# A change to a kernel

A Trainium2 kernel in raw Bass. Each change is traced through the code before it is run; then its result is given, and at the end why.

## The inputs

From the reference program:

~~~python
D_MODEL = 1024
BATCH = 1
SEQ = 256
DEPTH = 1
DEC_BATCH = 1
DEC_SEQ = 256
PAST_LEN = 128
N_MOD = 6
D_SGU = D_MODEL
CHUNK = 128
SGU_HEADS = D_SGU // 128
SGU_HEAD_DIM = D_SGU // SGU_HEADS
D_POOL = D_MODEL
POOL_WINDOWS = (2, 4, 8, 16)
POOL_GROUPS = len(POOL_WINDOWS)
POOL_GROUP_DIM = D_POOL // POOL_GROUPS
N_BRANCH = 2
D_IN = 2 * D_SGU + D_POOL + N_BRANCH * D_MODEL
N_GROUPS = 4
EXPERTS_PER_GROUP = 8
N_EXPERTS = N_GROUPS * EXPERTS_PER_GROUP
TOP_K = 2
D_EXPERT = D_MODEL // 2
EXPERT_BLOCK = 128
ALPHA = (2.0 * DEPTH) ** 0.25
BETA = (8.0 * DEPTH) ** -0.25
LN_EPS = 1e-5
kernel_name = "hybrid_sgu_pool_hmoe_encoder"
_drawn_inputs = setup_inputs
def setup_inputs(seed: int = 0) -> dict:
    key = jax.random.key(seed)
    ks = jax.random.split(key, 32)
    def nrm(k, shape, scale):
        return jax.random.normal(k, shape, jnp.float32) * scale
    L, D = DEPTH, D_MODEL
    return {
        "x_prompt": nrm(ks[0], (BATCH, SEQ, D), 1.0),
        "x_sample": nrm(ks[1], (DEC_BATCH, DEC_SEQ, D), 1.0),
        "c_prompt": nrm(ks[2], (BATCH, D), 1.0),
        "c_sample": nrm(ks[3], (DEC_BATCH, D), 1.0),
        "w_mod": nrm(ks[4], (L, D, N_MOD * D), 0.5 * D ** -0.5),
        "b_mod": nrm(ks[5], (L, N_MOD * D), 0.01),
        "w_in": nrm(ks[6], (L, D, D_IN), D ** -0.5),
        "b_in": nrm(ks[7], (L, D_IN), 0.01),
        "w_spatial": nrm(ks[8], (L, SGU_HEADS, CHUNK, CHUNK), CHUNK ** -0.5),
        "b_spatial": 1.0 + nrm(ks[9], (L, SGU_HEADS, CHUNK), 0.1),
        "sgu_g": 1.0 + nrm(ks[10], (L, D_SGU), 0.05),
        "sgu_b": nrm(ks[11], (L, D_SGU), 0.01),
        "w_pool": nrm(ks[12], (L, POOL_GROUPS, POOL_GROUP_DIM, POOL_GROUP_DIM), POOL_GROUP_DIM ** -0.5),
        "pool_scale": 1.0 + nrm(ks[13], (L, D_POOL), 0.05),
        "w_branch_a": nrm(ks[14], (L, D_SGU, D), D_SGU ** -0.5),
        "w_branch_b": nrm(ks[15], (L, D_POOL, D), D_POOL ** -0.5),
        "w_out": nrm(ks[16], (L, D, D), BETA * D ** -0.5),
        "ln1_g": 1.0 + nrm(ks[17], (L, D), 0.05),
        "ln1_b": nrm(ks[18], (L, D), 0.01),
        "w_router_group": nrm(ks[19], (L, D, N_GROUPS), D ** -0.5),
        "b_router_group": nrm(ks[20], (L, N_GROUPS), 0.01),
        "w_router_expert": nrm(ks[21], (L, D, N_EXPERTS), D ** -0.5),
        "b_router_expert": nrm(ks[22], (L, N_EXPERTS), 0.01),
        "w_exp_gate": nrm(ks[23], (L, N_EXPERTS, D, D_EXPERT), D ** -0.5),
        "w_exp_up": nrm(ks[24], (L, N_EXPERTS, D, D_EXPERT), D ** -0.5),
        "w_exp_down": nrm(ks[25], (L, N_EXPERTS, D_EXPERT, D), BETA * D_EXPERT ** -0.5),
        "ln2_g": 1.0 + nrm(ks[26], (L, D), 0.05),
        "ln2_b": nrm(ks[27], (L, D), 0.01),
    }
def setup_inputs(seed=0):
    import zlib
    import numpy as np
    out = dict(_drawn_inputs(seed))
    spreads = {}
    factors = {'b_mod': 8.0,
     'b_in': 8.0,
     'b_spatial': 8.0,
     'sgu_g': 22.994,
     'sgu_b': 64.0,
     'pool_scale': 8.0,
     'ln1_b': 5.219,
     'b_router_group': 57.491,
     'b_router_expert': 51.264,
     'ln2_b': 6.241}
    for name, (base, spread) in spreads.items():
        noise = np.random.default_rng([zlib.crc32(name.encode()), seed]).standard_normal(out[name].shape)
        drawn = base * np.exp(spread * noise) if base else spread * noise
        out[name] = __import__('jax').numpy.asarray(drawn.astype(out[name].dtype))
    for name, factor in factors.items():
        out[name] = (out[name] * factor).astype(out[name].dtype)
    return out
~~~

## The kernel

This version passes the check below. Parts that the changes do not touch are left out, as marked.

~~~python
import concourse.bass as bass
from concourse import mybir
from contextlib import ExitStack, contextmanager
D = 1024
REQ = 2
SEQ = 256
TOK = REQ * SEQ
KC = D // 128
TILES = TOK // 128
HALF = 64
D_IN = 5 * D
NEXP = 32
NGRP = 4
EPG = NEXP // NGRP
DE = D // 2
FC = DE // 128
CAP = 64
ASSIGN = 2 * TOK
FURTHER = ASSIGN // CAP
LAST_ROW = (NEXP + FURTHER) * CAP
ROUNDS = NEXP + FURTHER + 8
WINDOWS = (2, 4, 8, 16)
ALPHA = 2.0 ** 0.25
EPS = 1e-5
BIG = -3.0e38
C_ID, C_LT, C_ONE, C_SEL, C_EDGE, C_IOTA, C_END = 0, 128, 256, 384, 512, 576, 608
SEG_V, SEG_P, SEG_GB, SEG_WB, SEG_U, SEG_GA, SEG_WA, SEG_WO = range(8)
NBLK = 64
def hybrid_encoder(nc, x_prompt, x_sample, c_prompt, c_sample, w_mod, b_mod, w_in, b_in, w_spatial,
# ... lines 30 to 33 left out
    ALU, ACT, AX = mybir.AluOpType, mybir.ActivationFunctionType, mybir.AxisListType
    packed_x = nc.dram_tensor("packed_x", (ASSIGN + 8 * CAP, D), f32).ap()
    round_y = nc.dram_tensor("round_y", (ROUNDS * CAP, D), f32).ap()
    ctx = ExitStack()
    with ctx:
        base = (nc.sbuf_base + 63) // 64 * 64
        def at(name, shape, dt, off):
            return nc.alloc_sbuf_tensor_at(name, shape, dt, offset=base + off)
        def sem(name):
            return ctx.enter_context(nc.semaphore(name))
        K = 1024
        SLOT = 48 * K
# ... lines 46 to 71 left out
        cst = at("cst", [128, C_END], f32, S0)
# ... lines 73 to 87 left out
        T0 = S0 + 9728
# ... lines 89 to 91 left out
        PADW = SEQ + 16
# ... lines 93 to 101 left out
        h2 = at("h2", [128, TILES, D], f32, T0 + 8192)
        h2_t = [at(f"h2_t{i}", [128, KC, 128], f32, T0 + 24576 + 4096 * i) for i in range(2)]
        wr = at("wr", [128, KC, NGRP + NEXP], f32, T0 + 33280)
        Q0 = T0 + 34432
        br_bc = at("br_bc", [128, NGRP + NEXP], f32, Q0)
        lg = at("lg", [128, TILES, NGRP + NEXP], f32, Q0 + 160)
        onehot = at("onehot", [128, 2, TILES, NEXP], f32, Q0 + 736)
        st8 = at("st8", [128, TILES, KC, 6], f32, Q0 + 736)
        both = at("both", [128, TILES + 1, NEXP], bf16, Q0 + 1760)
        place = at("place", [128, TILES, NEXP], f32, T0)
        seltmp = at("seltmp", [128, TILES, NGRP, EPG], f32, Q0 + 2272)
        q = [at(f"q{i}", [128, TILES, EPG], f32, Q0 + 2784 + 128 * i) for i in range(7)]
        q1 = at("q1", [128, 16, TILES], f32, Q0 + 3680)
        prod = at("prod", [128, TILES, NEXP], f32, T0 + 1024)
        rounds = at("rounds", [128, 5, NEXP], f32, T0 + 1536)
        before_m = at("before_m", [128, 2, 128], bf16, T0 + 512)
        assert Q0 + 3936 + base <= nc.sbuf_usable_end
        xrows = [at(f"xrows{i}", [CAP, D], f32, T0 + 4096 * i) for i in range(3)]
        x_t = [at(f"x_t{i}", [128, KC, CAP], f32, T0 + 12288 + 2048 * i) for i in range(3)]
        sg = at("sg", [CAP, DE], f32, T0 + 18432)
        hid = at("hid", [CAP, DE], f32, T0 + 20480)
        hid_t = at("hid_t", [128, FC, CAP], f32, T0 + 22528)
        yout = [at(f"yout{i}", [128, 512], f32, o) for i, o in enumerate((T0 + 23552, S0 + 3584, S0 + 5632))]
        xrows_x = at("xrows_x", [CAP, D], f32, T0 + 25600)
        x_t_x = at("x_t_x", [128, KC, CAP], f32, T0 + 29696)
        sg_x = at("sg_x", [CAP, DE], f32, T0 + 31744)
        hid_x = at("hid_x", [CAP, DE], f32, T0 + 33792)
        hid_t_x = at("hid_t_x", [128, FC, CAP], f32, T0 + 35840)
        yout_x = at("yout_x", [128, 512], f32, T0 + 36864)
        B = [ctx.enter_context(nc.psum_tensor(f"bank{i}", [128, 512], f32)) for i in range(8)]
        Z = B[0:2]
        TR = B[2:4]
        MX = B[4:6]
        MOD = B[6]
        COL = B[7]
        ident = cst[:, C_ID:C_ID + 128]
        ones = cst[:, C_ONE:C_ONE + 128]
# ... lines 139 to 153 left out
        s_scat = sem("s_scat")
# ... lines 155 to 192 left out
        dve_tr = sem("dve_tr")
        dve_d = sem("dve_d")
        dve_dlo = sem("dve_dlo")
        dve_wplo = sem("dve_wplo")
        dve_plo = sem("dve_plo")
        dve_vln = sem("dve_vln")
        dve_a = sem("dve_a")
        dve_alo = sem("dve_alo")
        dve_m = sem("dve_m")
        dve_mlo = sem("dve_mlo")
        dve_h2 = sem("dve_h2")
        dve_rt = sem("dve_rt")
        pool_pad = sem("pool_pad")
        pool_c = sem("pool_c")
        pool_win = sem("pool_win")
        e_gu = [sem(f"e_gu{s}") for s in range(3)]
        e_dn = [sem(f"e_dn{s}") for s in range(3)]
        e_x = [sem(f"e_x{s}") for s in range(3)]
        y_st = [sem(f"y_st{s}") for s in range(3)]
        x_st = sem("x_st")
        x_first = sem("x_first")
        x_x = sem("x_x")
        m_sem = {n: sem("e_" + n) for n in ("xtr", "xt", "gum", "silu", "hid", "htr", "ht", "ym", "yo")}
        x_sem = {n: sem("x_" + n) for n in ("xtr", "xt", "gum", "silu", "hid", "htr", "ht", "ym", "yo")}
        f_g = [sem(f"f_g{i}") for i in range(TILES)]
# ... lines 218 to 228 left out
        class Chain:
            def __init__(self, e, s):
                self.e, self.s, self.base, self.n = e, s, 0, 0
            def did(self, ins):
                ins.then_inc(self.s, 1)
                self.n += 1
            def sync(self):
                self.e.wait_ge(self.s, self.base + self.n)
            @contextmanager
            def loop(self, trips, per):
                start = self.base + self.n
                with self.e.Fori(0, trips) as t:
                    self.base, self.n = start + t * per, 0
                    yield t
                    assert self.n == per, (self.n, per)
                self.base, self.n = start + trips * per, 0
        def win_cols(seg, unit):
            first = {SEG_U: 0, SEG_V: D, SEG_P: 2 * D, SEG_GA: 3 * D, SEG_GB: 4 * D}[seg] + 512 * unit
            return w_in[0, :, first:first + 512]
        def unit_source(u):
            seg, half = u // 2, u % 2
            if seg in (SEG_WB, SEG_WA, SEG_WO):
                w = {SEG_WB: w_branch_b, SEG_WA: w_branch_a, SEG_WO: w_out}[seg]
                src = w[0, :, 512 * half:512 * half + 512]
            else:
                src = win_cols(seg, half)
            return src.rearrange("(k p) n -> p k n", p=128)
        def mod_source(m):
            r, kc = m // KC, m % KC
            return w_mod[0, kc * 128:kc * 128 + 128, r * 2048:r * 2048 + 2048].rearrange("p (j n) -> p j n", j=4)
        def gate_src(w, e):
            return w[0, bass.ds(e, 1), :, :].rearrange("a (p k) n -> p (a k) n", p=128)
        @block.sync
        def _(sp):
            def load_unit(u):
                if u >= 2:
                    sp.wait_ge(dve_wlo, 4 * (u - 1))
                sp.dma_start(raw[:, u % 2, :, :], unit_source(u)).then_inc(s_w[u % 2], 16)
            def load_mod(m):
                if m - 10 >= 0:
                    sp.wait_ge(pe_mod, m - 1)
                sp.dma_start(modraw[:, m % 2, :, :], mod_source(m)).then_inc(s_m[m % 2], 16)
            sp.dma_start(cst[:, :], consts).then_inc(s_param, 16)
            sp.dma_start(prow[0:40, :], b_in[0, :].rearrange("(a n) -> a n", n=128)).then_inc(s_param, 16)
            sp.dma_start(prow[40:48, :], pool_scale[0, :].rearrange("(a n) -> a n", n=128)).then_inc(s_param, 16)
# ... lines 274 to 292 left out
            def load_gate_up(e, s):
                sp.dma_start(gate_w[s][:, :, :], gate_src(w_exp_gate, e)).then_inc(e_gu[s], 16)
                sp.dma_start(up_w[s][:, :, :], gate_src(w_exp_up, e)).then_inc(e_gu[s], 16)
            def load_down(e, s):
                sp.dma_start(down_w[s][:, :, :], gate_src(w_exp_down, e)).then_inc(e_dn[s], 16)
            def load_expert(e, s):
                load_gate_up(e, s)
                load_down(e, s)
# ... lines 301 to 307 left out
            def load_rows(e, s, off):
                half = CAP // 2
                if isinstance(e, int) and e < 3:
                    sp.dma_start(xrows[s][:, :], packed_x[bass.ds(off, CAP), :]).then_inc(e_x[s], 16)
                    return
                is_few = sp.value_load(few[0:1, bass.ds(e, 1)], min_val=0, max_val=1)
                with sp.If(is_few > 0):
                    sp.dma_start(xrows[s][0:half, :], packed_x[bass.ds(off, half), :]).then_inc(e_x[s], 16)
                with sp.If(is_few < 1):
                    sp.dma_start(xrows[s][:, :], packed_x[bass.ds(off, CAP), :]).then_inc(e_x[s], 16)
            def offset(e):
                return sp.value_load(tab[0:1, 0, bass.ds(e, 1)], min_val=0, max_val=ASSIGN)
            def next_expert(e, s):
                done = sp.value_load(tab[0:1, 2, bass.ds(e - 2, 1)], min_val=0, max_val=16)
                sp.wait_ge(m_sem["gum"], e - 2)
                sp.sem_inc(sp_go, 1)
                sp.wait_ge(x_sem["gum"], done + 1)
                sp.sem_inc(sp_go, 1)
                load_rows(e, s, offset(e))
                load_gate_up(e, s)
                sp.wait_ge(m_sem["ym"], e - 2)
                sp.sem_inc(sp_go, 1)
                sp.wait_ge(x_sem["ym"], done + 1)
                sp.sem_inc(sp_go, 1)
                load_down(e, s)
                load_further_rows(e)
            def load_further_rows(e):
                more = sp.value_load(tab[0:1, 1, bass.ds(e, 1)], min_val=0, max_val=7)
                first = sp.value_load(tab[0:1, 2, bass.ds(e, 1)], min_val=0, max_val=FURTHER)
                with sp.If(more > 0):
                    sp.wait_ge(x_sem["xtr"], first + 1)
                    sp.sem_inc(sp_go, 1)
                    sp.dma_start(xrows_x[:, :], packed_x[bass.ds(sp.snap(offset(e) + CAP), CAP), :]).then_inc(x_first, 16)
            sp.wait_ge(s_scat, 16 * 8)
            sp.wait_ge(x_st, 16)
            sp.wait_ge(dve_rt, 3)
            for e in range(3):
                load_rows(e, e, offset(e))
            for e in range(3):
                load_further_rows(e)
            with sp.Fori(0, 9) as t:
                for k in range(3):
                    next_expert(3 + 3 * t + k, k)
            next_expert(30, 0)
            next_expert(31, 1)
        @block.gpsimd
        def _(pool):
            ch = Chain(pool, pool_c)
            pool.dma_start(ws_raw[:, :, :], w_spatial[0, :, :, :].rearrange("h p q -> p h q")).then_inc(s_ws, 16)
            for j in range(4):
                for r in range(REQ):
                    pool.dma_start(modrow[32 * j + r:32 * j + r + 1, :, :],
                                   b_mod[0:1, :].rearrange("a (g j n) -> a g j n", g=3, j=4)[:, :, j, :]).then_inc(s_bmod, 16)
# ... lines 361 to 374 left out
            for n in range(8):
# ... lines 376 to 399 left out
                part, c, width = edges[-1]
                pool.tensor_tensor(part, part, cst[:, c:c + width], ALU.mult).then_inc(pool_win, 1)
            pool.wait_ge(dve_d, 8)
            pool.dma_start(sgu_bc[:, 0, :], sgu_g[0, :].partition_broadcast(128)).then_inc(s_sgu, 16)
# ... lines 404 to 420 left out
            for j in range(2):
                for i in range(TILES):
                    pool.indirect_dma_start(packed_x[0:ASSIGN, :], bass.IndirectOffsetOnAxis(pos[:, j, i:i + 1], 0),
                                            h2[:, i, :], None, bounds_check=ASSIGN - 1, oob_is_err=False).then_inc(s_scat, 16)
            pool.wait_ge(dve_rt, 3)
            def store(y, turn, done, rows):
                row = turn * CAP
                pool.dma_start(round_y[bass.ds(row, rows), 0:512], y[0:rows, :]).then_inc(done, 16)
                pool.dma_start(round_y[bass.ds(row, rows), 512:1024], y[64:64 + rows, :]).then_inc(done, 16)
            def expert(e, s):
                off = pool.value_load(tab[0:1, 0, bass.ds(e, 1)], min_val=0, max_val=ASSIGN)
                more = pool.value_load(tab[0:1, 1, bass.ds(e, 1)], min_val=0, max_val=7)
                first = pool.value_load(tab[0:1, 2, bass.ds(e, 1)], min_val=0, max_val=FURTHER)
                def load_further(r):
                    pool.wait_ge(x_sem["xtr"], first + r + 1)
                    pool.sem_inc(pool_go, 1)
                    pool.dma_start(xrows_x[:, :], packed_x[bass.ds(pool.snap(off + (r + 1) * CAP), CAP), :]).then_inc(x_x, 16)
                def store_further(r):
                    turn = pool.snap(e + 1 + first + r)
                    pool.wait_ge(x_sem["yo"], first + r + 2)
                    pool.sem_inc(pool_go, 1)
                    store(yout_x, turn, x_st, CAP)
                turn = pool.snap(first + e)
                pool.wait_ge(m_sem["yo"], e + 1)
                pool.sem_inc(pool_go, 1)
                is_few = pool.value_load(few[0:1, bass.ds(e, 1)], min_val=0, max_val=1)
                with pool.If(is_few > 0):
                    store(yout[s], turn, y_st[s], CAP // 2)
                with pool.If(is_few < 1):
                    store(yout[s], turn, y_st[s], CAP)
                with pool.If(more > 1):
                    with pool.Fori(0, more - 1) as r:
                        load_further(r + 1)
                        store_further(r)
                with pool.If(more > 0):
                    store_further(more - 1)
# ... lines 457 to 485 left out
        def _(pe):
            def mm(out, lhsT, rhs, start=True, stop=True):
                return pe.matmul(out, lhsT, rhs, start=start, stop=stop, skip_group_check=True)
# ... lines 489 to 494 left out
            def mod_unit(src, kc):
                for j in range(4):
                    x = mm(MOD[32 * j:32 * j + 2, :], silu_c[:, :, kc], src[:, j, :], start=(kc == 0), stop=(kc == KC - 1))
                x.then_inc(pe_mod, 1)
            def mod_cols(g, j):
                if j:
                    pe.wait_ge(pe_modcol, 4 * g + j)
                for k in range(4):
                    c = 4 * j + k
                    x = mm(COL[:, 2 * c:2 * c + 2], modrow[32 * j:32 * j + 2, g, 128 * k:128 * k + 128],
                           ident[32 * j:32 * j + 2, 32 * j:32 * j + 2])
                x.then_inc(pe_modcol, 1)
            def mod_units0(first, last):
                for m in range(first, last):
                    pe.wait_ge(s_m0[m % 4], 16 * (m // 4 + 1))
                    mod_unit(modraw0[:, m % 4, :, :], m)
# ... lines 511 to 537 left out
            def transposes(k, zs, trs):
                pe.wait_ge(act_z, zs)
                if trs is not None:
                    pe.wait_ge(dve_tr, trs)
                for c in range(TILES):
                    x = pe.transpose(TR[k][:, 128 * c:128 * c + 128], g32[k][:, 128 * c:128 * c + 128], ident)
                x.then_inc(pe_tr, 1)
# ... lines 545 to 631 left out
            def broadcast(vec, banks):
                for c in range(2):
                    ch_id = 2 * vec + c
                    g, j = ch_id // 4, ch_id % 4
                    x = mm(banks[c][:, :], cst[32 * j:32 * j + 2, C_SEL:C_SEL + 128], modrow[32 * j:32 * j + 2, g, :])
                x.then_inc(pe_bc, 1)
# ... lines 638 to 642 left out
            def h2_transposes(i):
                pe.wait_ge(dve_h2, i + 1)
                for hb in range(2):
                    if i:
                        pe.wait_ge(act_rt, 2 * i - 1 + hb)
                    for k in range(4):
                        kc = 4 * hb + k
                        x = pe.transpose(TR[hb][:, 128 * k:128 * k + 128], h2[:, i, 128 * kc:128 * kc + 128], ident)
                    x.then_inc(pe_rt, 1)
# ... lines 652 to 661 left out
            def count(first, last, lhsT, src, start=False, stop=False):
                w = last - first + 1
                return mm(B[1][:, NEXP * first:NEXP * (last + 1)], lhsT,
                          both[:, src:src + w, :].rearrange("p i n -> p (i n)"), start=start, stop=stop)
# ... lines 666 to 669 left out
            x.then_inc(pe_lg, 1)
            def x_transposes(rows, bank, s):
                pe.sem_inc(pe_go, 1)
                view = rows[:, :].rearrange("c (p k) -> c k p", k=KC)
                for kc in range(KC):
                    x = pe.transpose(bank[:, CAP * kc:CAP * kc + CAP], view[:, kc, :], ident[0:CAP, 0:CAP])
                x.then_inc(s["xtr"], 1)
            def gate_up(xt, s, bank, sm):
                for kc in range(KC):
                    mm(bank[0:CAP, :], xt[:, kc, :], gate_w[s][:, kc, :], start=(kc == 0), stop=(kc == KC - 1))
                    x = mm(bank[CAP:128, :], xt[:, kc, :], up_w[s][:, kc, :], start=(kc == 0), stop=(kc == KC - 1))
                x.then_inc(sm["gum"], 1)
            def h_transposes(hd, bank, sm):
                pe.sem_inc(pe_go, 1)
                view = hd[:, :].rearrange("c (p f) -> c f p", f=FC)
                for fc in range(FC):
                    x = pe.transpose(bank[:, CAP * fc:CAP * fc + CAP], view[:, fc, :], ident[0:CAP, 0:CAP])
                x.then_inc(sm["htr"], 1)
            def down(ht, s, bank, sm):
                for fc in range(FC):
                    mm(bank[0:CAP, :], ht[:, fc, :], down_w[s][:, fc, 0:512], start=(fc == 0), stop=(fc == FC - 1))
                    x = mm(bank[CAP:128, :], ht[:, fc, :], down_w[s][:, fc, 512:1024], start=(fc == 0), stop=(fc == FC - 1))
                x.then_inc(sm["ym"], 1)
            def expert(e, s, turn, last=False):
                pe.wait_ge(e_gu[s], 32 * (turn + 1))
                pe.wait_ge(m_sem["xt"], e + 1)
                gate_up(x_t[s], s, B[0], m_sem)
                if not last:
                    n = (s + 1) % 3
                    pe.wait_ge(e_x[n], 16 * (turn + 1 + (1 if n == 0 else 0)))
                    x_transposes(xrows[n], B[2], m_sem)
                pe.wait_ge(m_sem["hid"], e + 1)
                h_transposes(hid, B[3], m_sem)
                pe.wait_ge(m_sem["ht"], e + 1)
                pe.wait_ge(e_dn[s], 16 * (turn + 1))
                if not (isinstance(e, int) and e == 0):
                    pe.wait_ge(m_sem["yo"], e)
                down(hid_t, s, B[1], m_sem)
                more = pe.value_load(tab[0:1, 1, bass.ds(e, 1)], min_val=0, max_val=7)
                first = pe.value_load(tab[0:1, 2, bass.ds(e, 1)], min_val=0, max_val=16)
                def further_round(turns):
                    pe.wait_ge(x_sem["yo"], turns + 1)
                    x_transposes(xrows_x, B[6], x_sem)
                    pe.wait_ge(x_sem["xt"], turns + 1)
                    gate_up(x_t_x, s, B[4], x_sem)
                    pe.wait_ge(x_sem["hid"], turns + 1)
                    h_transposes(hid_x, B[7], x_sem)
                    pe.wait_ge(x_sem["ht"], turns + 1)
                    down(hid_t_x, s, B[5], x_sem)
                with pe.If(more > 0):
                    having = pe.value_load(tab[0:1, 3, bass.ds(e, 1)], min_val=0, max_val=FURTHER)
                    others = pe.value_load(tab[0:1, 4, bass.ds(e, 1)], min_val=0, max_val=FURTHER)
                    pe.wait_ge(x_first, 16 * (having + 1))
                    pe.sem_inc(pe_go, 1)
                    further_round(first)
                    with pe.If(more > 1):
                        with pe.Fori(1, more) as r:
                            pe.wait_ge(x_x, 16 * (others + r))
                            pe.sem_inc(pe_go, 1)
                            further_round(pe.snap(first + r))
            pe.sem_inc(x_sem["xtr"], 1)
            pe.sem_inc(x_sem["ym"], 1)
            pe.sem_inc(x_sem["gum"], 1)
            pe.wait_ge(dve_rt, 3)
            pe.wait_ge(s_scat, 16 * 8)
            for _ in range(6):
                mm(B[1][:, :], ident, cst[:, 0:512])
            pe.wait_ge(e_x[0], 16)
            x_transposes(xrows[0], B[2], m_sem)
            for k in range(3):
                expert(k, k, 0)
            with pe.Fori(1, 10) as t:
                for k in range(3):
                    expert(3 * t + k, k, t)
            expert(30, 0, 10)
            expert(31, 1, 10, last=True)
            broadcast(5, (B[0], B[2]))
        @block.scalar
        def _(act):
            def copy(out, in_, scale=1.0):
                return act.activation(out, in_, ACT.Copy, scale=scale)
            def split_hi(b):
                u = b // 4
                act.wait_ge(s_w[u % 2], 16 * (u // 2 + 1))
                if b >= 2:
                    act.wait_ge(pe_blk, b - 1)
                copy(w_hi[b % 2][:, :, :], raw[:, u % 2, :, 128 * (b % 4):128 * (b % 4) + 128]).then_inc(act_whi, 1)
            act.wait_ge(dve_pro, 1)
            act.activation(silu_c[:, :, :].rearrange("p r k -> p (r k)"), COL[:, 48:64], ACT.Silu).then_inc(act_pro, 1)
# ... lines 759 to 761 left out
            for i in range(TILES):
                act.wait_ge(pe_xt, i + 1)
                for hb in range(2):
                    src = B[2 * (i % 2) + hb][:, :].rearrange("p (k r n) -> p k r n", k=4, r=REQ)
                    copy(n_view[:, 4 * hb:4 * hb + 4, :, i, :], src).then_inc(act_nt, 1)
            split_hi(0)
            act.wait_ge(dve_aff, 1)
# ... lines 769 to 773 left out
            split_hi(1)
            def run(seg, n, evac=None):
                b = 8 * seg + n
                if evac:
                    act.wait_ge(pe_blk, b + 1)
                    evac(n, n % 2, b)
                if b + 2 < NBLK:
                    split_hi(b + 2)
            def ev_v(n, i, b):
                if b >= 2:
                    act.wait_ge(pe_tr, b - 1)
                act.activation(g32[i][:, :], Z[i][:, :], ACT.Gelu_apprx_tanh, bias=pcol[:, 8 + n:9 + n]).then_inc(act_z, 1)
            for n in range(8):
                run(SEG_V, n, ev_v)
            def d_high(n):
                act.wait_ge(dve_d, n + 1)
                if n >= 2:
                    act.wait_ge(pe_pool, 2 * (n // 2))
                copy(d_hi[:, n % 2, :], d32[n % 2][:, :]).then_inc(act_dhi, 1)
            def pool_w_high(g):
                act.wait_ge(s_wp, 16)
                if g:
                    act.wait_ge(pe_pool, 2 * g)
                copy(wp_hi[:, :, :], wp_raw[:, g, :, :]).then_inc(act_wphi, 1)
            def pool_evac(g):
                for o in range(2):
                    act.wait_ge(pe_pool, 2 * g + o + 1)
                    if g:
                        act.wait_ge(dve_plo, 2 * g + o - 1)
                    act.activation(g32[o][:, :], MX[o][:, :], ACT.Copy,
                                   scale=pcol[:, 40 + 2 * g + o:41 + 2 * g + o]).then_inc(act_pt, 1)
                    act.wait_ge(act_pt, 2 * g + o + 1)
                    copy(a_hi[:, 2 * g + o, :], g32[o][:, :]).then_inc(act_phi, 1)
            def ev_p(n, i, b):
                if n >= 2:
                    act.wait_ge(dve_d, n - 1)
                else:
                    act.wait_ge(pool_pad, 2)
                    act.wait_ge(x_st, 16)
                act.activation(zpad[i][:, :, 8:8 + SEQ], Z[i][:, :].rearrange("p (r s) -> p r s", r=REQ),
                               ACT.Identity, bias=pcol[:, 16 + n:17 + n]).then_inc(act_z, 1)
            def pool_steps(n):
                if n:
                    d_high(n - 1)
                if n == 1:
                    pool_w_high(0)
                if n >= 4 and n % 2 == 0:
                    if n == 4:
                        act.wait_ge(dve_tr, 8)
                    pool_evac(n // 2 - 2)
                    if n < 10:
                        pool_w_high(n // 2 - 1)
# ... lines 826 to 828 left out
            def sigmoid(dst, col):
                def ev(n, i, b):
                    act.activation(dst[:, n, :], Z[i][:, :], ACT.Sigmoid, bias=pcol[:, col + n:col + n + 1]).then_inc(act_z, 1)
                return ev
# ... lines 833 to 845 left out
            def a_high(n):
                act.wait_ge(dve_a, n + 1)
                copy(a_hi[:, n, :], d32[n % 2][:, :]).then_inc(act_ahi, 1)
            def ev_u(n, i, b):
                if n >= 2:
                    act.wait_ge(dve_a, n - 1)
                act.activation(g32[i][:, :], Z[i][:, :], ACT.Gelu_apprx_tanh, bias=pcol[:, n:n + 1]).then_inc(act_z, 1)
# ... lines 853 to 861 left out
            for n in range(8):
                run(SEG_WA, n)
                act.wait_ge(dve_m, n + 1)
                copy(h_hi[:, n, :], d32[n % 2][:, :]).then_inc(act_mhi, 1)
            def ev_o(n, i, b):
                act.wait_ge(pe_tr, 8 + n - 1)
                for r in range(REQ):
                    x = act.activation(g32[i][:, :].rearrange("p (i r n) -> p i r n", i=TILES, r=REQ)[:, :, r, :],
                                       Z[i][:, SEQ * r:SEQ * r + SEQ].rearrange("p (i n) -> p i n", i=TILES), ACT.Copy,
                                       scale=mod_t[:, 2, n, r:r + 1])
                x.then_inc(act_z, 1)
# ... lines 873 to 877 left out
            def root2(i):
                act.wait_ge(dve_st, 4 + i)
                act.activation(rs[:, 6, i:i + 1], rs[:, 5, i:i + 1], ACT.Sqrt).then_inc(act_sq, 1)
            root2(0)
            for i in range(TILES):
                if i + 1 < TILES:
                    root2(i + 1)
                for hb in range(2):
                    act.wait_ge(pe_rt, 2 * i + hb + 1)
                    if i >= 2:
                        act.wait_ge(pe_lg, i - 1)
                    copy(h2_t[i % 2][:, 4 * hb:4 * hb + 4, :], TR[hb][:, :].rearrange("p (k n) -> p k n", k=4)).then_inc(act_rt, 1)
            act.wait_ge(dve_st, 8)
            act.activation(q1[:, 2:6, :].rearrange("p k i -> p (k i)"), q1[:, 6:10, :].rearrange("p k i -> p (k i)"), ACT.Exp).then_inc(act_rt, 1)
            act.wait_ge(dve_st, 9)
            act.activation(q1[:, 12, :], q1[:, 11, :], ACT.Exp).then_inc(act_rt, 1)
            act.wait_ge(dve_h2, TILES)
            copy(res[:, :, :], res[:, :, :], scale=ALPHA).then_inc(act_res, 1)
            def round_(sm, banks, sgb, ht, y, n, ones, stored, count):
                act.wait_ge(sm["gum"], n + ones + 1)
                act.activation(sgb[:, :], banks[0][0:CAP, :], ACT.Silu).then_inc(sm["silu"], 1)
                act.wait_ge(sm["htr"], n + 1)
                copy(ht[:, :, :].rearrange("p f c -> p (f c)"), banks[2][:, 0:FC * CAP]).then_inc(sm["ht"], 1)
                act.wait_ge(sm["ym"], n + ones + 1)
                if count is not None:
                    act.wait_ge(stored, count)
                copy(y[:, :], banks[1][:, :]).then_inc(sm["yo"], 1)
            act.sem_inc(x_sem["yo"], 1)
            act.wait_ge(dve_rt, 3)
            def expert(e, s, turn):
                round_(m_sem, (B[0], B[1], B[3]), sg, hid_t, yout[s], e, 0, y_st[s],
                       None if isinstance(turn, int) and turn == 0 else 32 * turn)
                more = act.value_load(tab[0:1, 1, bass.ds(e, 1)], min_val=0, max_val=7)
                first = act.value_load(tab[0:1, 2, bass.ds(e, 1)], min_val=0, max_val=FURTHER)
                with act.If(more > 0):
                    with act.Fori(0, more) as r:
                        turns = act.snap(first + r)
                        round_(x_sem, (B[4], B[5], B[7]), sg_x, hid_t_x, yout_x, turns, 1, x_st, 32 * turns + 16)
            for k in range(3):
                expert(k, k, 0)
            with act.Fori(1, 10) as t:
                for k in range(3):
# ... lines 920 to 922 left out
            def root(k):
                act.wait_ge(dve_st, 10 + k)
                act.activation(rs[:, 1, 2 * k:2 * k + 2], rs[:, 0, 2 * k:2 * k + 2], ACT.Sqrt).then_inc(act_sq, 1)
            for i in range(TILES):
# ... lines 927 to 930 left out
                else:
                    copy(y_first[i][:, :], y_first[i][:, :], scale=route_w[:, 0, i:i + 1]).then_inc(f_w, 1)
            root(0)
            for i in range(2):
# ... lines 935 to 944 left out
        def _(dve):
            ch = Chain(dve, dve_c)
            def link(ins):
                ch.did(ins)
                ch.sync()
            sq = [0]
            def rstd(first, w):
                c = slice(first, first + w)
                ch.sync()
                dve.tensor_scalar(rs[:, 0, c], mv[:, c, 1], EPS, None, ALU.add).then_inc(dve_st, 1)
                sq[0] += 1
                dve.wait_ge(act_sq, sq[0])
                link(dve.reciprocal(rs[:, 2, c], rs[:, 1, c]))
                link(dve.tensor_tensor(rs[:, 3, c], rs[:, 2, c], rs[:, 2, c], ALU.mult))
                link(dve.tensor_tensor(rs[:, 3, c], rs[:, 3, c], rs[:, 0, c], ALU.mult))
                link(dve.tensor_scalar(rs[:, 3, c], rs[:, 3, c], -0.5, 1.5, ALU.mult, ALU.add))
                link(dve.tensor_tensor(rs[:, 2, c], rs[:, 2, c], rs[:, 3, c], ALU.mult))
            def stats(src, i):
                for hb in range(2):
                    ch.did(dve.bn_stats(st[:, i, hb, :], src[:, 512 * hb:512 * hb + 512]))
                ch.sync()
                ch.did(dve.bn_aggr(mv[:, i, :], st[:, i, :, :].rearrange("p a b -> p (a b)")))
# ... lines 967 to 980 left out
            def mod_rows(g, done):
                dve.wait_ge(pe_mod, 8 * (g + 1))
                for j in range(4):
                    rows = modrow[32 * j:32 * j + 2, g, :]
                    x = dve.tensor_tensor(rows, MOD[32 * j:32 * j + 2, :], rows, ALU.add)
                    if g == 0 or j == 3:
                        x.then_inc(done, 1)
            def mod_cols(g, tiles):
                n = 8 * tiles
                dve.wait_ge(pe_modcol, 4 * g + tiles)
                dve.tensor_copy(mod_t[:, 2 * g:2 * g + tiles // 2, :, :].rearrange("p v k r -> p (v k r)"), COL[:, 0:n]).then_inc(dve_col, 1)
            def split_lo(b):
                u = b // 4
                par = b % 2
                dve.wait_ge(act_whi, b + 1)
                dve.tensor_tensor(w_lo[par][:, :, :], raw[:, u % 2, :, 128 * (b % 4):128 * (b % 4) + 128],
                                  w_hi[par][:, :, :].bitcast(f32), ALU.subtract).then_inc(dve_wlo, 1)
# ... lines 998 to 1005 left out
            def h_low(kc):
                dve.tensor_tensor(h_lo[:, kc, :], n_t[:, kc, :], h_hi[:, kc, :].bitcast(f32), ALU.subtract).then_inc(dve_hlo, 1)
# ... lines 1008 to 1019 left out
            def v_rows(n):
                dve.wait_ge(pe_tr, n + 1)
                dve.tensor_copy(v_nat[:, :, 128 * n:128 * n + 128],
                                TR[n % 2][:, :].rearrange("p (c n) -> p c n", c=TILES)).then_inc(dve_tr, 1)
# ... lines 1024 to 1028 left out
            def centred(n):
                g = n // 2
                w = WINDOWS[g]
                dve.wait_ge(pool_win, n + 1)
                dve.wait_ge(act_z, 8 + n + 1)
                if n >= 2:
                    dve.wait_ge(dve_dlo, n - 1)
                dve.scalar_tensor_tensor(out=d32[n % 2][:, :].rearrange("p (r s) -> p r s", r=REQ),
                                         in0=wsum[(g + 1) % 2][:, :, 8 - w // 2:8 - w // 2 + SEQ], scalar=1.0 / w,
                                         in1=zpad[n % 2][:, :, 8:8 + SEQ], op0=ALU.mult, op1=ALU.subtract).then_inc(dve_d, 1)
            def d_low(n):
                dve.wait_ge(act_dhi, n + 1)
                dve.tensor_tensor(d_lo[:, n % 2, :], d32[n % 2][:, :], d_hi[:, n % 2, :].bitcast(f32), ALU.subtract).then_inc(dve_dlo, 1)
            def pool_w_low(g):
                dve.wait_ge(act_wphi, g + 1)
                dve.tensor_tensor(wp_lo[:, :, :], wp_raw[:, g, :, :], wp_hi[:, :, :].bitcast(f32), ALU.subtract).then_inc(dve_wplo, 1)
            def pool_low(g):
                for o in range(2):
                    dve.wait_ge(act_phi, 2 * g + o + 1)
                    dve.tensor_tensor(a_lo[:, 2 * g + o, :], g32[o][:, :], a_hi[:, 2 * g + o, :].bitcast(f32),
                                      ALU.subtract).then_inc(dve_plo, 1)
            def pool_steps(n):
                if n >= 2:
                    d_low(n - 2)
                if n >= 5 and n % 2 == 1:
                    pool_low((n - 5) // 2)
                if 1 <= n <= 8:
                    centred(n - 1)
# ... lines 1057 to 1065 left out
            def v_norm(i):
                row = v_nat[:, i, :]
                link(dve.scalar_tensor_tensor(out=row, in0=row, scalar=mv[:, i, 0:1], in1=sgu_bc[:, 0, :], op0=ALU.subtract, op1=ALU.mult))
                dve.scalar_tensor_tensor(out=row, in0=row, scalar=rs[:, 2, i:i + 1], in1=sgu_bc[:, 1, :],
                                         op0=ALU.mult, op1=ALU.add).then_inc(dve_vln, 1)
# ... lines 1071 to 1108 left out
            def a_low(n):
                dve.wait_ge(act_ahi, n + 1)
                dve.tensor_tensor(a_lo[:, n, :], d32[n % 2][:, :], a_hi[:, n, :].bitcast(f32), ALU.subtract).then_inc(dve_alo, 1)
# ... lines 1112 to 1141 left out
            def block_stats(n):
                dve.wait_ge(dve_tr, 8 + n + 1)
                for i in range(TILES):
                    ch.did(dve.bn_stats(st8[:, i, n, :], res[:, i, 128 * n:128 * n + 128]))
            dve.wait_ge(s_xres, 32)
            def residual(n):
                dve.wait_ge(pe_tr, 8 + n + 1)
                part = res[:, :, 128 * n:128 * n + 128]
                dve.scalar_tensor_tensor(out=part, in0=part, scalar=ALPHA, in1=TR[n % 2][:, :].rearrange("p (c n) -> p c n", c=TILES),
                                         op0=ALU.mult, op1=ALU.add).then_inc(dve_tr, 1)
# ... lines 1152 to 1167 left out
            def gain1(i):
                row = res[:, i, :]
                return after(0, lambda: dve.scalar_tensor_tensor(out=row, in0=row, scalar=mv[:, i, 0:1], in1=ln1_bc[:, 0, :],
                                                                 op0=ALU.subtract, op1=ALU.mult))
            def bias1(i, gained):
                row = res[:, i, :]
                return after(gained, lambda: dve.scalar_tensor_tensor(out=row, in0=row, scalar=rs[:, 2, i:i + 1], in1=ln1_bc[:, 1, :],
                                                                      op0=ALU.mult, op1=ALU.add))
            def after(mark, emit):
                if mark:
                    dve.wait_ge(dve_c, mark)
                ch.did(emit())
                return ch.n
            def variance2(i, mark):
                for hb in range(2):
                    last = after(mark, lambda: dve.bn_stats(st[:, i, hb, :], res[:, i, 512 * hb:512 * hb + 512]))
                last = after(last, lambda: dve.bn_aggr(mv2[:, i, :], st[:, i, :, :].rearrange("p a b -> p (a b)")))
                dve.wait_ge(dve_c, last)
                dve.tensor_scalar(rs[:, 5, i:i + 1], mv2[:, i, 1:2], EPS, None, ALU.add).then_inc(dve_st, 1)
            def col(k, i):
                return rs[:, k, i:i + 1]
# ... lines 1189 to 1202 left out
                if i == 0:
                    dve.wait_ge(pe_bc, 2)
                part = [slice(512 * c, 512 * c + 512) for c in range(2)]
                k = [after(0, lambda c=c: dve.scalar_tensor_tensor(out=h2[:, i, part[c]], in0=res[:, i, part[c]], scalar=mv2[:, i, 0:1],
                                                                   in1=B[4 + c][:, :], op0=ALU.subtract, op1=ALU.mult)) for c in range(2)]
                dve.wait_ge(dve_c, n)
                for c in range(2):
                    dve.wait_ge(dve_c, k[c])
                    x = dve.scalar_tensor_tensor(out=h2[:, i, part[c]], in0=h2[:, i, part[c]], scalar=col(7, i), in1=B[6 + c][:, :],
                                                 op0=ALU.mult, op1=ALU.add)
                x.then_inc(dve_h2, 1)
            ch.sync()
            dve.wait_ge(pe_lg, TILES)
            NL = NGRP + NEXP
            link(dve.tensor_tensor(lg[:, :, :], B[0][:, 0:256].rearrange("p (i n) -> p i n", i=TILES)[:, :, 0:NL],
                                   br_bc[:, :].rearrange("p (a n) -> p a n", a=1).broadcast_to([128, TILES, NL]), ALU.add))
            def iota(w):
                return cst[:, C_IOTA:C_IOTA + w].rearrange("p (a n) -> p a n", a=1).broadcast_to([128, TILES, w])
            def col(k, w):
                return q1[:, k, :].rearrange("p (i a) -> p i a", a=1).broadcast_to([128, TILES, w])
            def first_max(src, w, kmax, kidx, tmp, out):
                link(dve.tensor_reduce(q1[:, kmax, :], src, AX.X, ALU.max))
                link(dve.tensor_tensor(tmp, src, col(kmax, w), ALU.is_equal))
                link(dve.scalar_tensor_tensor(out=tmp, in0=tmp, scalar=-64.0, in1=iota(w), op0=ALU.mult, op1=ALU.add))
                link(dve.tensor_reduce(q1[:, kidx, :], tmp, AX.X, ALU.min))
                link(dve.tensor_tensor(out, tmp, col(kidx, w), ALU.is_equal))
# ... lines 1229 to 1232 left out
            first_max(lgg, NGRP, 0, 1, q[0][:, :, 0:NGRP], oh_g)
            dve.tensor_tensor(q1[:, 6:10, :].rearrange("p g i -> p i g"), lgg, col(0, NGRP), ALU.subtract).then_inc(dve_st, 1)
            link(dve.tensor_tensor(seltmp[:, :, :, :], lg[:, :, NGRP:].rearrange("p i (g e) -> p i g e", g=NGRP),
                                   oh_g.rearrange("p i (g a) -> p i g a", a=1).broadcast_to([128, TILES, NGRP, EPG]), ALU.mult))
# ... lines 1237 to 1239 left out
            first_max(q[5][:, :, :], EPG, 13, 1, q[3][:, :, :], q[6][:, :, :])
            dve.tensor_tensor(q1[:, 11, :], q1[:, 13, :], q1[:, 10, :], ALU.subtract).then_inc(dve_st, 1)
            for j, oh in enumerate((q[4], q[6])):
                for i in range(TILES):
# ... lines 1244 to 1260 left out
            link(dve.tensor_copy(cnt, totals))
            link(dve.tensor_tensor_scan(cum, ones[:, 0:NEXP], cnt, 0.0, ALU.mult, ALU.add))
            link(dve.tensor_tensor(start, cum, cnt, ALU.subtract))
            link(dve.tensor_tensor(place[:, :, :], B[1][:, 0:NEXP * TILES].rearrange("p (i n) -> p i n", i=TILES),
                                   start.rearrange("p (a n) -> p a n", a=1).broadcast_to([128, TILES, NEXP]), ALU.add))
            for j in range(2):
                link(dve.tensor_tensor(prod[:, :, :], onehot[:, j, :, :], place[:, :, :], ALU.mult))
                link(dve.tensor_reduce(q1[:, j, :], prod[:, :, :], AX.X, ALU.add))
                x = dve.tensor_copy(pos[:, j, :], q1[:, j, :])
                if j == 0:
                    link(x)
            x.then_inc(dve_rt, 1)
            further, upto, earlier = rounds[:, 0, :], rounds[:, 1, :], rounds[:, 2, :]
            link(dve.tensor_copy(tab[0:1, 0, 0:NEXP], start[0:1, :]))
            link(dve.tensor_scalar(further, cnt, float(CAP), None, ALU.is_gt))
            for k in range(2, TOK // CAP):
                link(dve.scalar_tensor_tensor(out=further, in0=cnt, scalar=float(CAP * k), in1=further, op0=ALU.is_gt, op1=ALU.add))
            link(dve.tensor_copy(tab[0:1, 1, 0:NEXP], further[0:1, :]))
            link(dve.tensor_tensor_scan(upto, ones[:, 0:NEXP], further, 0.0, ALU.mult, ALU.add))
            link(dve.tensor_tensor(earlier, upto, further, ALU.subtract))
            link(dve.tensor_copy(tab[0:1, 2, 0:NEXP], earlier[0:1, :]))
            link(dve.tensor_copy(tab[0:1, 2, NEXP:NEXP + 1], upto[0:1, NEXP - 1:NEXP]))
            link(dve.tensor_scalar(rounds[:, 3, :], further, 0.0, None, ALU.is_gt))
            link(dve.tensor_tensor_scan(rounds[:, 4, :], ones[:, 0:NEXP], rounds[:, 3, :], 0.0, ALU.mult, ALU.add))
            link(dve.tensor_tensor(rounds[:, 3, :], rounds[:, 4, :], rounds[:, 3, :], ALU.subtract))
# ... lines 1286 to 1288 left out
            link(dve.tensor_tensor(earlier, earlier, cst[:, C_IOTA:C_IOTA + NEXP], ALU.add))
            link(dve.tensor_scalar(earlier, earlier, float(CAP), None, ALU.mult))
            link(dve.tensor_tensor(place[:, :, :], B[1][:, 0:NEXP * TILES].rearrange("p (i n) -> p i n", i=TILES),
                                   earlier.rearrange("p (a n) -> p a n", a=1).broadcast_to([128, TILES, NEXP]), ALU.add))
            for j in range(2):
                link(dve.tensor_tensor(prod[:, :, :], onehot[:, j, :, :], place[:, :, :], ALU.mult))
                link(dve.tensor_reduce(q1[:, j, :], prod[:, :, :], AX.X, ALU.add))
                x = dve.tensor_copy(pos_y[:, j, :], q1[:, j, :])
                if j == 0:
                    link(x)
            x.then_inc(dve_rt, 1)
            dve.wait_ge(dve_rt, 3)
            dve.wait_ge(s_scat, 16 * 8)
            dve.wait_ge(m_sem["xtr"], 1)
            dve.tensor_copy(x_t[0][:, :, :].rearrange("p k c -> p (k c)"), B[2][:, :]).then_inc(m_sem["xt"], 1)
            def expert(e, s, last=False):
                dve.wait_ge(m_sem["silu"], e + 1)
                dve.tensor_tensor(hid[:, :], B[0][CAP:128, :], sg[:, :], ALU.mult).then_inc(m_sem["hid"], 1)
                if not last:
                    dve.wait_ge(m_sem["xtr"], e + 2)
                    dve.tensor_copy(x_t[(s + 1) % 3][:, :, :].rearrange("p k c -> p (k c)"), B[2][:, :]).then_inc(m_sem["xt"], 1)
                more = dve.value_load(tab[0:1, 1, bass.ds(e, 1)], min_val=0, max_val=7)
                first = dve.value_load(tab[0:1, 2, bass.ds(e, 1)], min_val=0, max_val=16)
                with dve.If(more > 0):
                    with dve.Fori(0, more) as r:
                        turns = dve.snap(first + r)
                        dve.wait_ge(x_sem["xtr"], turns + 2)
                        dve.tensor_copy(x_t_x[:, :, :].rearrange("p k c -> p (k c)"), B[6][:, :]).then_inc(x_sem["xt"], 1)
                        dve.wait_ge(x_sem["silu"], turns + 1)
                        dve.tensor_tensor(hid_x[:, :], B[4][CAP:128, :], sg_x[:, :], ALU.mult).then_inc(x_sem["hid"], 1)
# ... lines 1319 to 1358 left out
_INS = ["x_prompt", "x_sample", "c_prompt", "c_sample", "w_mod", "b_mod", "w_in", "b_in", "w_spatial",
# ... lines 1360 to 1379 left out
def kernel(**inputs):
# ... lines 1381 to 1386 left out
    for name in _INS:
        a = _np.ascontiguousarray(inputs[name])
        arrays[f"in_{name}"] = a
        args.append(nc.dram_tensor(f"in_{name}", a.shape, _mybir.dt.from_np(a.dtype), kind="ExternalInput").ap())
    arrays["in_consts"] = constants()
    args.append(nc.dram_tensor("in_consts", (128, C_END), _mybir.dt.float32, kind="ExternalInput").ap())
    for i in range(REQ):
        args.append(nc.dram_tensor(f"out_{i}", (1, SEQ, D), _mybir.dt.float32, kind="ExternalOutput").ap())
# ... lines 1395 to 1398 left out
~~~

## The check

Each version is built for the chip and then run in the instruction-level simulator with its race detector on. The run must end, and the outputs must be finite and agree with the reference within bounds. A version can fail by a data race, a semaphore race, a deadlock, NaN or inf, wrong values, a read of memory that it has not written, or a refusal by the build. The simulator fills memory that was never written with NaN and refuses most reads of bytes that still belong to an earlier tile.

## Change 1, to the kernel above

~~~diff
--- before.py
+++ after.py
@@ -114,16 +114,18 @@
         q1 = at("q1", [128, 16, TILES], f32, Q0 + 3680)
         prod = at("prod", [128, TILES, NEXP], f32, T0 + 1024)
         rounds = at("rounds", [128, 5, NEXP], f32, T0 + 1536)
+        slots = at("slots", [128, CAP], f32, T0 + 2176)
+        sel = [at(f"sel{j}", [128, TILES, CAP], f32, T0 + 2432 + 1024 * j) for j in range(2)]
         before_m = at("before_m", [128, 2, 128], bf16, T0 + 512)
         assert Q0 + 3936 + base <= nc.sbuf_usable_end
         xrows = [at(f"xrows{i}", [CAP, D], f32, T0 + 4096 * i) for i in range(3)]
-        x_t = [at(f"x_t{i}", [128, KC, CAP], f32, T0 + 12288 + 2048 * i) for i in range(3)]
+        x_t = [at(f"x_t{i}", [128, KC, CAP], f32, T0 + o) for i, o in enumerate((29696, 14336, 16384))]
         sg = at("sg", [CAP, DE], f32, T0 + 18432)
         hid = at("hid", [CAP, DE], f32, T0 + 20480)
         hid_t = at("hid_t", [128, FC, CAP], f32, T0 + 22528)
         yout = [at(f"yout{i}", [128, 512], f32, o) for i, o in enumerate((T0 + 23552, S0 + 3584, S0 + 5632))]
         xrows_x = at("xrows_x", [CAP, D], f32, T0 + 25600)
-        x_t_x = at("x_t_x", [128, KC, CAP], f32, T0 + 29696)
+        x_t_x = at("x_t_x", [128, KC, CAP], f32, T0 + 12288)
         sg_x = at("sg_x", [CAP, DE], f32, T0 + 31744)
         hid_x = at("hid_x", [CAP, DE], f32, T0 + 33792)
         hid_t_x = at("hid_t_x", [128, FC, CAP], f32, T0 + 35840)
@@ -202,6 +204,9 @@
         dve_mlo = sem("dve_mlo")
         dve_h2 = sem("dve_h2")
         dve_rt = sem("dve_rt")
+        dve_sel = sem("dve_sel")
+        pe_sel = sem("pe_sel")
+        act_sel = sem("act_sel")
         pool_pad = sem("pool_pad")
         pool_c = sem("pool_c")
         pool_win = sem("pool_win")
@@ -341,10 +346,12 @@
             sp.wait_ge(s_scat, 16 * 8)
             sp.wait_ge(x_st, 16)
             sp.wait_ge(dve_rt, 3)
+            sp.wait_ge(m_sem["xtr"], 1)
             for e in range(3):
                 load_rows(e, e, offset(e))
             for e in range(3):
                 load_further_rows(e)
+            sp.wait_ge(e_x[0], 16)
             with sp.Fori(0, 9) as t:
                 for k in range(3):
                     next_expert(3 + 3 * t + k, k)
@@ -727,15 +734,18 @@
                             pe.wait_ge(x_x, 16 * (others + r))
                             pe.sem_inc(pe_go, 1)
                             further_round(pe.snap(first + r))
+            pe.wait_ge(dve_sel, 1)
+            for i in range(TILES):
+                for c in range(2):
+                    x = mm(B[3][CAP * c:CAP * c + CAP, :], sel[0][:, i, :], h2[:, i, 512 * c:512 * c + 512],
+                           start=(i == 0), stop=(i == TILES - 1))
+            x.then_inc(pe_sel, 1)
+            pe.wait_ge(act_sel, 2)
+            x_transposes(xrows_x, B[2], m_sem)
             pe.sem_inc(x_sem["xtr"], 1)
             pe.sem_inc(x_sem["ym"], 1)
             pe.sem_inc(x_sem["gum"], 1)
             pe.wait_ge(dve_rt, 3)
-            pe.wait_ge(s_scat, 16 * 8)
-            for _ in range(6):
-                mm(B[1][:, :], ident, cst[:, 0:512])
-            pe.wait_ge(e_x[0], 16)
-            x_transposes(xrows[0], B[2], m_sem)
             for k in range(3):
                 expert(k, k, 0)
             with pe.Fori(1, 10) as t:
@@ -891,6 +901,9 @@
             act.activation(q1[:, 2:6, :].rearrange("p k i -> p (k i)"), q1[:, 6:10, :].rearrange("p k i -> p (k i)"), ACT.Exp).then_inc(act_rt, 1)
             act.wait_ge(dve_st, 9)
             act.activation(q1[:, 12, :], q1[:, 11, :], ACT.Exp).then_inc(act_rt, 1)
+            act.wait_ge(pe_sel, 1)
+            for c in range(2):
+                copy(xrows_x[:, 512 * c:512 * c + 512], B[3][CAP * c:CAP * c + CAP, :]).then_inc(act_sel, 1)
             act.wait_ge(dve_h2, TILES)
             copy(res[:, :, :], res[:, :, :], scale=ALPHA).then_inc(act_res, 1)
             def round_(sm, banks, sgb, ht, y, n, ones, stored, count):
@@ -904,6 +917,7 @@
                 copy(y[:, :], banks[1][:, :]).then_inc(sm["yo"], 1)
             act.sem_inc(x_sem["yo"], 1)
             act.wait_ge(dve_rt, 3)
+            act.wait_ge(s_scat, 16 * 8)
             def expert(e, s, turn):
                 round_(m_sem, (B[0], B[1], B[3]), sg, hid_t, yout[s], e, 0, y_st[s],
                        None if isinstance(turn, int) and turn == 0 else 32 * turn)
@@ -1212,6 +1226,8 @@
                                                  op0=ALU.mult, op1=ALU.add)
                 x.then_inc(dve_h2, 1)
             ch.sync()
+            ch.did(dve.tensor_copy(slots[:, 0:NEXP], cst[:, C_IOTA:C_IOTA + NEXP]))
+            ch.did(dve.tensor_scalar(slots[:, NEXP:CAP], cst[:, C_IOTA:C_IOTA + NEXP], float(NEXP), None, ALU.add))
             dve.wait_ge(pe_lg, TILES)
             NL = NGRP + NEXP
             link(dve.tensor_tensor(lg[:, :, :], B[0][:, 0:256].rearrange("p (i n) -> p i n", i=TILES)[:, :, 0:NL],
@@ -1270,6 +1286,11 @@
                 if j == 0:
                     link(x)
             x.then_inc(dve_rt, 1)
+            for j in range(2):
+                ch.did(dve.tensor_tensor(sel[j][:, :, :], slots[:, :].rearrange("p (a n) -> p a n", a=1).broadcast_to([128, TILES, CAP]),
+                                         q1[:, j, :].rearrange("p (i a) -> p i a", a=1).broadcast_to([128, TILES, CAP]), ALU.is_equal))
+            ch.sync()
+            dve.tensor_tensor(sel[0][:, :, :], sel[0][:, :, :], sel[1][:, :, :], ALU.add).then_inc(dve_sel, 1)
             further, upto, earlier = rounds[:, 0, :], rounds[:, 1, :], rounds[:, 2, :]
             link(dve.tensor_copy(tab[0:1, 0, 0:NEXP], start[0:1, :]))
             link(dve.tensor_scalar(further, cnt, float(CAP), None, ALU.is_gt))
@@ -1298,9 +1319,9 @@
                     link(x)
             x.then_inc(dve_rt, 1)
             dve.wait_ge(dve_rt, 3)
-            dve.wait_ge(s_scat, 16 * 8)
             dve.wait_ge(m_sem["xtr"], 1)
             dve.tensor_copy(x_t[0][:, :, :].rearrange("p k c -> p (k c)"), B[2][:, :]).then_inc(m_sem["xt"], 1)
+            dve.wait_ge(s_scat, 16 * 8)
             def expert(e, s, last=False):
                 dve.wait_ge(m_sem["silu"], e + 1)
                 dve.tensor_tensor(hid[:, :], B[0][CAP:128, :], sg[:, :], ALU.mult).then_inc(m_sem["hid"], 1)
~~~

### Trace

1. Hunks in order.
 - Layout: adds `slots` (T0+2176) and `sel0`, `sel1` (T0+2432, T0+3456); `x_t[0]` moves to T0+29696 and `x_t_x` to T0+12288.
 - Semaphores: adds `dve_sel`, `pe_sel`, `act_sel`.
 - Sync queue: adds `m_sem["xtr"]` ≥ 1 before the row loads and `e_x[0]` ≥ 16 before the loop.
 - PE: eight selection matmuls into `B[3]`, then `x_transposes(xrows_x, B[2], m_sem)`. The `s_scat` wait, six matmuls on `B[1]`, the `e_x[0]` wait and the transposes of `xrows[0]` go.
 - ACT: two copies `B[3]` to `xrows_x`; later a wait on `s_scat`.
 - DVE: fills `slots`, builds and sums `sel`, moves the `s_scat` wait below the first `x_t[0]` copy.

2. Bytes from T0.
 - `place` 0–512, `before_m` 512–1024, `prod` 1024–1536, `rounds` 1536–2176 (5·32·4 = 640), `slots` 2176–2432, `sel0` 2432–3456, `sel1` 3456–4480. They abut without overlap.
 - `h2` 8192–24576, `h2_t` 24576–32768, `xrows_x` 25600–29696, new `x_t[0]` 29696–31744, `sg_x` from 31744.
 - `x_t_x` 12288–14336, `x_t[1]` from 14336.
 Among the expert buffers the move is a plain swap. `xrows[0]` covers `slots`, `sel0` and part of `sel1`; `xrows[1]` covers the rest. Earlier tenants of T0+2176 are in left-out lines; the new writes follow `ch.sync()` after all `h2` work.

3. Are `slots` and `sel` well formed? `slots[:, 0:NEXP]` takes the iota, the other half iota plus 32.0, so 0..63 if the iota is 0..31, as its use as expert index implies (`constants` is not shown). Both are `ch.did`, and the next `link` waits for them. `q1[:, 0, :]` and `q1[:, 1, :]` hold the positions: each `tensor_reduce` is linked, and the `pos_y` loop that reuses them comes after the `ch.sync()` that follows both compares. The sum of `sel` also follows that sync. The broadcasts have the form of `col` and `iota`. This is ordered.

4. Are the values expert 0's rows? Expert 0 starts at position 0. There are 1024 assignments with distinct positions, so slots 0..63 each match exactly one (token, j). A token in two slots has two ones in its row of `sel0`, which is correct. `sel[0][:, i, :]` is [128, 64], `h2` slice [128, 512], output [64, 512]: sum over four tiles yields `packed_x` rows 0..63. For c = 0 and 1 the outputs lie on partitions 0–63 and 64–127, so the interleaved groups start in different quadrants of the bank. The Trainium skill's PSUM page states that groups in different quadrants of one bank are independent. All 128 partitions of `B[3]` are written before ACT reads them.

5. Is `B[3]` free at the first selection matmul? It is `TR[1]`, last copied out by ACT to `h2_t`. `dve_sel` follows DVE's `dve.wait_ge(pe_lg, TILES)`, and the logits consume `h2_t`, hence those copies (the PE waits on `act_rt` there are left out). `h2` itself is complete, since `h2_transposes` waits `dve_h2` up to 4. `B[2]` is free by the same chain.

6. ACT copies: `act.wait_ge(pe_sel, 1)`, then two writes into `xrows_x`, over `h2_t`. Its PE readers ended before `pe_lg` reached 4, which leads through `dve_sel` to `pe_sel`. The c = 1 copy reads partitions 64–127 and writes 0–63; both starts are quadrant starts. PE waits `act_sel` 2 before reading `xrows_x` and before later `h_transposes` reuse `B[3]`.

7. Does the cycle close into a deadlock? ACT issues both `Exp` activations before waiting on `pe_sel`, so DVE gets its weights and reaches `dve_sel`. PE then needs only `dve_sel` and `act_sel`. Sync waits for `m_sem["xtr"]`, which needs none of the loads behind it. `act_res` comes later, after `pe_sel`; its printed producer has no printed consumer on this path. Nothing waits in a ring.

8. `xrows_x` against the further rows. PE's `sem_inc(x_sem["xtr"], 1)` now follows transposes that read `xrows_x`; a sequencer increment is no sign of completion, as the Trainium skill's PSUM page warns. Could sync then load `xrows_x` too soon through `x_sem["xtr"]` ≥ first + 1 = 1? No: sync has already passed `sp.wait_ge(m_sem["xtr"], 1)`, attached to the last transpose. Pool's loads need at least 2 on `x_sem["xtr"]`, hence a real further round. That line closes it.

9. Sync loads over `sel0`, `sel1` and `h2` tile 0 (`xrows[2]`, 8192–12288): selection matmuls finished before `act_sel`, hence before `m_sem["xtr"]`; scatters finished by `s_scat` 128; DVE's routing by `dve_rt` 3.

10. Removed `s_scat` wait on PE: who relied on it? ACT writes `sg` (18432) and `hid_t`, `yout[0]` inside `h2`, which the scatters read; ACT now waits `s_scat` itself. DVE's `x_t[0]` at 29696 lies beyond 24576, so copying before its own `s_scat` wait is harmless; `hid`, `x_t[1]`, `x_t_x` come after that wait. PE writes only PSUM. Pool stores wait `m_sem["yo"]`.

11. Semaphore `e_x[0]`: load 0 still adds 16, with no reader of its data. Without a wait, load 3 could be in flight on the same semaphore; `sp.wait_ge(e_x[0], 16)` stands before the loop, so only load 0 can satisfy it. PE for expert 2 waits 16·(0+1+1) = 32, loads 0 and 3. Middle, t = 5, k = 2: 16·7 = 112, loads 0, 3, …, 18. Last, expert 29: 176 for load 30, the eleventh. Counts hold. It also orders the two writes of `xrows[0]`.

12. `m_sem["xtr"]`: one transposes group before, one now; DVE's `e + 2` waits stay right. `pe_go` counts one in `x_transposes` as before. Expert 0's `gate_up` writes `B[0]` after `dve_rt` 3, so DVE's logit read is over; `down` writes `B[1]` after DVE's last read of the counts. The dropped matmuls on `B[1]` left no value in use, as `down` starts with `start=True`. `B[2]` is refilled only after `m_sem["xt"]` 1.

13. Late tenants: `combine` and its buffers are left out. Their gathers read `round_y`, so they follow the rounds; any clash with the swapped places cannot be seen.

14. Weighing: no fault found. The riskiest new access is the early use of `xrows_x` ahead of sync's further-row load, closed by `sp.wait_ge(m_sem["xtr"], 1)`; next is ACT's `sg` over `h2`, closed by `act.wait_ge(s_scat, 16 * 8)`. The forecast is that the version passes, with residual doubt about unprinted tenants of T0+2176–4480.

Verdict before the run: it passes the check (chance of passing: 86 in 100).

### Result

The version passed the check.

## Why change 1 passed

A near version failed with a data race:

~~~text
RaceCondition: Single-core race (core 0)
WRITE(xrows0_144) without proper synchronization with prior op WRITE(xrows0_144) that updates e_x0 to 16, but this WRITE only waited on e_x0 >= 0. Both are SDMA packets (numbered per (queue, engine) ring, over the whole run, in the order their producers registered them): prior is packets on HWDGE queue of SP (qSPDynamicHW) engines 0,1,2,3,4,5,6,7,8,9,10,11,12,13,14,15 (#56 on engine 0); current is packets on HWDGE queue of SP (qSPDynamicHW) engines 0,1,2,3,4,5,6,7,8,9,10,11,12,13,14,15 (#59 on engine 0): same ring (engine 0), but no packet from #56 up to (not including) #59 carries DMB or WB,  [cut]
[cut]
~~~

From that version to this one:

~~~diff
--- before.py
+++ after.py
@@ -352,4 +352,5 @@
             for e in range(3):
                 load_further_rows(e)
+            sp.wait_ge(e_x[0], 16)
             with sp.Fori(0, 9) as t:
                 for k in range(3):
~~~

The weak place is the first refill of `xrows[0]`. Expert 0's rows now come from `xrows_x`, so PE no longer runs `pe.wait_ge(e_x[0], 16)` or transposes `xrows[0]` for expert 0, yet sync still loads that buffer and adds 16 to `e_x[0]`. In the kernel before the change, that PE wait preceded expert 0's matmuls. `next_expert(3, 0)` waits `m_sem["gum"]` for 1, so the first load had landed before the second was issued.

After the change `m_sem["gum"]` no longer carries that fact. PE's first wait on `e_x[0]` is expert 2's, for 32, which needs load 3 itself. The near version fails there: the message names two writes of `xrows0`, the prior taking `e_x0` to 16, the current having waited only for `e_x0 >= 0`. The message gives packets rather than experts, but the pair is load 0 and load 3: load 0 is the first to add to `e_x0`, and every later load of the slot after load 3 follows PE's wait for 32. The added `sp.wait_ge(e_x[0], 16)` before the loop restores the order.

The deciding rule is on the Trainium skill's DMA page: two DMAs on the same engine and queue are not ordered, and only the full completion count shows that data has landed. The message's same-ring remark agrees. From expert 6 on, earlier loads of slot 0 are covered by PE's `e_x[n]` waits.

On a chip. No chip run of this version is shown, and a pass in the simulator leaves that open.

The trace in hindsight. The forecast was right. Step 11 decided it: it found that load 0 has no reader, that load 3 could be in flight, and that the new wait "also orders the two writes of `xrows[0]`". Its counts recompute: 32, 112 and 176. One step has a false detail: step 10 puts "`yout[0]` inside `h2`", but `yout[0]` spans T0+23552 to T0+25600 and `h2` ends at T0+24576; ACT's `s_scat` wait covers the overlap all the same. The doubts on unprinted tenants in steps 2 and 13 are settled for the simulator's run only; step 5 leaned on left-out PE waits, and step 3 on the unprinted `constants`.

To carry over. When a change stops consuming the result of a DMA that is still issued, check whether the removed completion wait also ordered that DMA before the next write of the same buffer.
